# A change to a kernel

A Trainium2 kernel in Tile for eight cores. Each change is traced through the code before it is run; then its result is given, and at the end why.

## The inputs

From the reference program:

~~~python
D_MODEL = 1024
BATCH = 1
SEQ = 1024
DEPTH = 1
GRID_W = 64
HEAD_DIM = 64
N_HEADS_DIL = 8
N_HEADS_NA = 8
WIDTH_DIL = N_HEADS_DIL * HEAD_DIM
WIDTH_NA = N_HEADS_NA * HEAD_DIM
DIL_PATTERNS = ((128, 1), (512, 4), (2048, 16))
QUERY_BLOCK = 64
NA_ROWS_MAX = 8
NA_COLS = 16
T5_BUCKETS = 32
T5_MAX_DISTANCE = 1024
D_FF = 2816
CONV_WIDTH = 3
RMS_EPS = 1e-6
IN_SPLITS = (WIDTH_DIL, WIDTH_DIL, WIDTH_DIL, WIDTH_NA, WIDTH_NA, WIDTH_NA, D_MODEL, D_MODEL)
IN_COLS = sum(IN_SPLITS)
kernel_name = "hybrid_dilated_neighbourhood_gated_encoder"
_drawn_inputs = setup_float32
def setup_float32(seed: int = 0) -> dict:
    key = jax.random.key(0)
    ks = jax.random.split(key, 20)
    f32 = jnp.float32
    nrm = lambda k, shape, s: (jax.random.normal(k, shape, f32) * s)
    return {
        "x": nrm(ks[0], (BATCH, SEQ, D_MODEL), 1.0),
        "c": nrm(ks[1], (BATCH, D_MODEL), 1.0),
        "w_ada": nrm(ks[2], (DEPTH, D_MODEL, 6 * D_MODEL), D_MODEL ** -0.5),
        "b_ada": nrm(ks[3], (DEPTH, 6 * D_MODEL), 0.02),
        "g_mix": 1.0 + nrm(ks[4], (DEPTH, D_MODEL), 0.02),
        "w_in": nrm(ks[5], (DEPTH, D_MODEL, IN_COLS), D_MODEL ** -0.5),
        "rel_bias": nrm(ks[6], (T5_BUCKETS, N_HEADS_DIL), 0.5),
        "na_rpb": nrm(ks[7], (DEPTH, N_HEADS_NA, 2 * NA_ROWS_MAX - 1, 2 * NA_COLS - 1), 0.5),
        "w_branch_dil": nrm(ks[8], (DEPTH, WIDTH_DIL, D_MODEL), WIDTH_DIL ** -0.5),
        "w_branch_na": nrm(ks[9], (DEPTH, WIDTH_NA, D_MODEL), WIDTH_NA ** -0.5),
        "w_out": nrm(ks[10], (DEPTH, D_MODEL, D_MODEL), D_MODEL ** -0.5),
        "g_ffn": 1.0 + nrm(ks[11], (DEPTH, D_MODEL), 0.02),
        "w_up": nrm(ks[12], (DEPTH, D_MODEL, 2 * D_FF), D_MODEL ** -0.5),
        "conv_w": nrm(ks[13], (DEPTH, CONV_WIDTH, 2 * D_FF), CONV_WIDTH ** -0.5),
        "conv_b": nrm(ks[14], (DEPTH, 2 * D_FF), 0.01),
        "w_down": nrm(ks[15], (DEPTH, D_FF, D_MODEL), D_FF ** -0.5),
        "g_final": 1.0 + nrm(ks[16], (D_MODEL,), 0.02),
    }
def setup_float32(seed=0):
    import zlib
    import numpy as np
    out = dict(_drawn_inputs(seed))
    spreads = {}
    factors = {'g_mix': 8.0, 'g_ffn': 4.053, 'conv_b': 21.502, 'g_final': 8.289}
    for name, (base, spread) in spreads.items():
        noise = np.random.default_rng([zlib.crc32(name.encode()), seed]).standard_normal(out[name].shape)
        drawn = base * np.exp(spread * noise) if base else spread * noise
        out[name] = __import__('jax').numpy.asarray(drawn.astype(out[name].dtype))
    for name, factor in factors.items():
        out[name] = (out[name] * factor).astype(out[name].dtype)
    return out
def setup_inputs():
    return {k: jnp.asarray(v).astype(jnp.bfloat16) for k, v in setup_float32(0).items()}
~~~

## The kernel

This version passes the check below. Parts that the changes do not touch are left out, as marked.

~~~python
import math
import numpy as np
import concourse.bass as bass
import concourse.tile as tile
from concourse import mybir
from concourse.libnrt import PhysicalAddress, get_dma_mask_from_physical, logical_to_physical_core_id
DT = mybir.dt
BF = DT.bfloat16
F32 = DT.float32
F32R = DT.float32r
ALU = mybir.AluOpType
AF = mybir.ActivationFunctionType
AX = mybir.AxisListType
ET = mybir.EngineType
# ... lines 15 to 37 left out
def _consts():
# ... lines 39 to 56 left out
    out["identb"] = ident.astype(b)
    out["flip"] = np.ascontiguousarray(ident[::-1]).astype(b)
# ... lines 59 to 70 left out
    for qg in range(2):
        row = 8 * qg + qr
        start = np.clip(row - 4, 0, 8)
        kr = np.arange(12) + (0 if qg == 0 else 4)
        rm[:, qg] = np.where((kr[None] >= start[:, None]) & (kr[None] < start[:, None] + 8), 0.0, NEG)
    cm = np.zeros((128, 3, 32), np.float32)
    for i, (q0, k0) in enumerate(((0, 0), (16, 8), (48, 32))):
        col = q0 + qc
        start = np.clip(col - 8, 0, 48)
        kc = k0 + np.arange(32)
# ... lines 81 to 87 left out
    res["cbf"] = np.concatenate(
        [out["identb"], out["flip"], out["namask"], out["selT"].reshape(128, 512)], 1
# ... lines 90 to 94 left out
def kernel(tc, ins, outs):
    nc = tc.nc
    V, A, G, P, S = nc.vector, nc.scalar, nc.gpsimd, nc.tensor, nc.sync
# ... lines 98 to 109 left out
    pid_a = A.partition_id()
    par_a = A.snap(pid_a % 2)
    par_g = G.snap(G.partition_id() % 2)
    es = ExitStack()
    with es:
        W = es.enter_context(tc.sbuf_pool(name="W", bufs=1))
        D = es.enter_context(tc.tile_pool(name="D", bufs=1, space=bass.MemoryType.DRAM))
        PS = es.enter_context(tc.psum_pool(name="PS", bufs=1))
        def psA(shape, dtype, name):
            return PS.tile(shape, dtype, name=name, tag="A", bufs=5)
        def psB(shape, dtype, name):
            return PS.tile(shape, dtype, name=name, tag="A", bufs=5)
        def psG(shape, dtype, name):
            return PS.tile(shape, dtype, name=name, tag="G", bufs=1)
        def psO(shape, dtype, name):
            return PS.tile(shape, dtype, name=name, tag="O", bufs=2)
# ... lines 126 to 135 left out
        A.activation(warm[:, 0:1], epst[0:1, :], AF.Tanh)
        def inv_rms(dst, parts, n):
            V.tensor_reduce(parts[:, n : n + 1], parts[:, 0:n], axis=AX.X, op=ALU.add)
            A.activation(dst[:], parts[:, n : n + 1], AF.Sqrt, scale=1.0 / 1024, bias=epst[:])
            V.reciprocal(dst[:], dst[:])
# ... lines 141 to 149 left out
        phA = tc.alloc_tile_pool(name="phA", bufs=1)
        vec = W.tile([24, 128], BF, name="vec")
        A.dma_start(out=vec[0:8, :], in_=ins["c"][0].rearrange("(k p) -> k p", p=128))
        cbf = W.tile([128, 888], BF, name="cbf")
        A.dma_start(out=cbf[:], in_=C["cbf"][:, :])
        identb, flipb, namask = cbf[:, 0:128], cbf[:, 128:256], cbf[:, 256:376]
        selT = cbf[:, 376:888].rearrange("p (r q) -> p r q", r=4)
        wa1 = W.tile([128, 8, 256], BF, name="wa1", tag="wa")
        for k in range(0, 8, 4):
            S.dma_start(
                out=wa1[:, k : k + 4, :],
                in_=w_ada[128 * k : 128 * k + 512, bass.ds(pid_s * 256, 256)].rearrange("(k p) c -> p k c", p=128),
            )
        badar = phA.tile([1, 768], BF, name="badar")
        S.dma_start(out=badar[:, 0:256], in_=ins["b_ada"][:, bass.ds(pid_s * 256, 256)])
# ... lines 165 to 179 left out
        G.memset(relb[32:34, :], 1.0)
        rp0 = W.tile([24, 64], BF, name="rp0")
        G.memset(rp0[:], 0.0)
        G.dma_start(out=rp0[4:19, 16:47], in_=ins["na_rpb"][0, 0])
        G.dma_start(out=relb[0:32, :], in_=ins["rel_bias"][:, :])
        onehot = phA.tile([34, N1 + N2], BF, name="onehot", tag="tb")
        G.dma_start(out=onehot[:], in_=C["onehot"][:, :])
        rscr = D.tile([24, 64], BF, name="rscr")
        G.dma_start(out=rscr[:], in_=rp0[:])
# ... lines 189 to 193 left out
        ones1 = W.tile([1, 2], BF, name="ones1")
        V.memset(ones1[:, 0:1], 1.0)
        V.memset(ones1[:, 1:2], 0.0)
        onesf = W.tile([128, 128], F32, name="onesf")
        V.memset(onesf[:], 1.0)
        def colvec(i, name):
            pv_ = psB([128, 8 * i], BF, "pv" + name)
            P.transpose(pv_[:], vec[0 : 8 * i, :], identb[0 : 8 * i, 0 : 8 * i])
            cv_ = W.tile([128, 8 * i], F32, name="cv" + name)
            V.tensor_copy(cv_[:], pv_[:])
            return cv_
        colc = colvec(1, "c")
        th = W.tile([128, 8], F32, name="th")
        A.activation(th[:], colc[:], AF.Tanh, scale=0.5)
        thc = W.tile([128, 8], F32, name="thc")
        V.scalar_tensor_tensor(thc[:], th[:], 1.0, colc[:], op0=ALU.add, op1=ALU.mult)
# ... lines 210 to 230 stand in the diff
                d = r ^ k
                send(c1, n1, arm, r, d, ada1[:, 2 * r : 2 * r + 2], ada1s[:], c1.sems[0], c1.sems[3])
        c1.wait_inc(c1.sems[0], 96, acquire=[ada1[:]], expected_ns=2000)
        V.tensor_copy(xt[0:1, 3, 0:1], ada1s[0:1, 0:1])
        colg = colvec(3, "g")
        S.dma_start(out=xt[:, 3, :], in_=x_d[384:512, :])
        S.dma_start(out=cf32[:, 0:128], in_=C["cf32"][:, 0:128])
        load_wq((2, 3, 4, 5))
        for t in range(4, 8):
            S.dma_start(out=xt[:, t, :], in_=x_d[128 * t : 128 * t + 128, :])
        S.dma_start(out=cf32[:, 128:644], in_=C["cf32"][:, 128:644])
        S.dma_start(out=xown[:], in_=x_d[bass.ds(pid_s * 128, 128), :])
        S.dma_start(out=badar[:, 256:768], in_=ins["b_ada"][:, bass.ds(pid_s * 512 + 2048, 512)])
# ... lines 244 to 253 left out
                in_=ins["conv_b"][0, bass.ds(off, 1408)].rearrange("(f p) -> f p", p=128),
            )
        hmk = W.tile([128, 2], F32, name="hmk")
        S.dma_start(out=hmk[:], in_=C["halomask"][bass.ds(pid_s, 1), :].to_broadcast([128, 2]))
        G.dma_start(
            out=Zf[:], in_=_ap(rscr[:], 0, [[64, 8], [1, 16], [1, 1024]]),
        )
        brow = phA.tile([1, N1 + N2], BF, name="brow", tag="ta")
        for i, (a0, n) in enumerate(((0, N1), (N1, N2))):
            pb = psB([1, n], F32, f"pbr{i}")
            P.matmul(pb[:], lhsT=relb[:], rhs=onehot[:, a0 : a0 + n], start=True, stop=True)
# ... lines 265 to 271 stand in the diff
        )
        xT = W.tile([128, 8, 1024], F32R, name="xT", tag="big2")
        ss = W.tile([128, 9], F32, name="ss")
        rstd = W.tile([128, 9], F32, name="rstd")
        P1 = phA.tile([128, 8, 256], BF, name="P1")
        rstdb = phA.tile([128, 1024], F32, name="rstdb", tag="t4")
        def square_sum(src, col, on_act):
            if on_act:
                A.activation(P1[:, 0:4, :].rearrange("p a b -> p (a b)"), src, AF.Square, accum_out=ss[:, col : col + 1])
            else:
                V.tensor_tensor_reduce(
                    P1[:, 4:8, :].rearrange("p a b -> p (a b)"), src, src, scale=1.0, scalar=0.0, op0=ALU.mult, op1=ALU.add,
                    accum_out=ss[:, col : col + 1],
                )
        def stats(lo, hi, name):
            A.activation(ss[:, lo:hi], ss[:, lo:hi], AF.Sqrt, scale=1.0 / 1024, bias=epst[:])
            V.reciprocal(rstd[:, lo:hi], ss[:, lo:hi])
        def transpose_x(h):
            for kp in range(4):
                pt = psA([128, 2, 512], BF, f"ptx{h}_{kp}")
                for kk in range(2):
                    k = 2 * kp + kk
                    for q in range(4):
                        P.transpose(
                            pt[:, kk, 128 * q : 128 * q + 128], xt[:, 4 * h + q, 128 * k : 128 * k + 128], identb
                        )
                dst = xT[:, 2 * kp : 2 * kp + 2, 512 * h : 512 * h + 512]
                if kp % 2 == 0:
                    A.copy(dst, pt[:])
                else:
                    V.tensor_copy(dst, pt[:])
# ... lines 303 to 309 left out
        def spread_rstd(h):
            pr = psB([128, 512], F32, f"pr{h}")
            for q in range(4):
                P.matmul(
                    pr[:, 128 * q : 128 * q + 128],
                    lhsT=rstd[:, 4 * h + q : 4 * h + q + 1].to_broadcast([128, 128]), rhs=identf, start=True, stop=True,
                )
            A.copy(rstdb[:, 512 * h : 512 * h + 512], pr[:])
        V.tensor_copy(P1[0:1, 0, 0:1], siluc[0:1, 0, 0:1])
        A.activation(warm[:, 2:3], siluc[0:1, 0, 0:1], AF.Sqrt, scale=0.0)
# ... lines 320 to 322 left out
        V.scalar_tensor_tensor(aco[:], ada1[:, 8:16], 1.0, colg[:, 8:16], op0=ALU.add, op1=ALU.mult)
        wqr = W.tile([128, 8, 384], F32R, name="wqr", tag="bwA")
        def fold(ct, e):
            for kh in range(2):
                ks, cs_ = slice(4 * kh, 4 * kh + 4), slice(128 * ct, 128 * ct + 128)
                e.tensor_tensor(
                    wqr[:, ks, cs_], wqb[:, ks, cs_], aco[:, ks].unsqueeze(2).to_broadcast([128, 4, 128]), op=ALU.mult
                )
        fold(0, V)
        fold(1, G)
# ... lines 333 to 337 left out
        qT = phA.tile([128, 1024], F32R, name="qT")
        kT = phA.tile([128, 1024], F32R, name="kT")
        vT = phA.tile([128, 1024], BF, name="vT")
        bq = W.tile([128, 3], F32, name="bq")
        def qkv(h, ct):
            sl = slice(512 * h, 512 * h + 512)
            pq = psB([128, 512], F32, f"pq{h}{ct}")
            for k in range(8):
                P.matmul(
                    pq[:], lhsT=wqr[:, k, 128 * ct : 128 * ct + 128], rhs=xT[:, k, sl],
                    start=(k == 0), stop=(k == 7),
                )
            if h == 0 and ct == 0:
                spread_rstd(0)
                pbq = psO([128, 3, 2], F32, "pbq")
                for c_ in range(3):
                    for k in range(8):
                        P.matmul(
                            pbq[:, c_, :], lhsT=wqb[:, k, 128 * c_ : 128 * c_ + 128], rhs=bhl[:, k, :],
                            start=(k == 0), stop=(k == 7), skip_group_check=True,
# ... lines 358 to 363 stand in the diff
                A.activation(qT[0:64, sl], tq[0:64, :], AF.Identity, scale=0.125, bias=bq[0:64, 0:1])
                A.activation(
                    qT[64:128, sl].rearrange("d (b r c) -> d r b c", b=4, c=16),
                    tq[64:128, :].rearrange("d (r b c) -> d r b c", b=4, c=16), AF.Identity, scale=0.125,
                    bias=bq[64:128, 0:1],
                )
            else:
                A.activation((kT if ct == 1 else vT)[:, sl], tq[:], AF.Identity, bias=bq[:, ct : ct + 1])
        qkv(0, 0)
        qkv(0, 1)
        token_squares(1)
        transpose_x(1)
        token_stats(1)
# ... lines 377 to 383 stand in the diff
            (Zf[:, 0:512], 512, Z[:, 0:8, :].rearrange("p a b -> p (a b)")),
            (Zf[:, 512:1024], 512, Z[:, 8:16, :].rearrange("p a b -> p (a b)")),
        )
        def flip_bias(i):
            src, n, dst = flips[i]
            pfl = psB([128, n], F32, f"pfl{i}")
            P.matmul(pfl[:], lhsT=flipb, rhs=src, start=True, stop=True)
            A.copy(dst, pfl[:])
        xho = phA.tile([128, 1024], BF, name="xho", tag="xh")
        V.tensor_scalar(xho[:], xown[:], rstd[:, 8:9], None, op0=ALU.mult)
        pxo = psB([128, 8, 128], BF, "pxo")
        for k in range(8):
            P.transpose(pxo[:, k, :], xho[:, 128 * k : 128 * k + 128], identb)
        hown = phA.tile([128, 8, 128], BF, name="hown")
        for k in range(8):
            V.tensor_scalar(
                hown[:, k, :], pxo[:, k, :], aco[:, k : k + 1], ada1[:, k : k + 1], op0=ALU.mult, op1=ALU.add
            )
        flip_bias(0)
        qkv(1, 0)
        qkv(1, 1)
        for i in range(1, 4):
            flip_bias(i)
        nab = phA.tile([128, 2, 3, 12, 32], BF, name="nab")
        for qg in range(2):
            e0 = 4 if qg == 0 else 0
            eng = G
            for ci, sh in enumerate((0, -8, -16)):
                dst = nab[:, qg, ci, :, :]
                eng.tensor_tensor(
                    dst, Z[:, e0 : e0 + 12, 16 + sh : 48 + sh],
                    namask[:, 12 * qg : 12 * qg + 12].unsqueeze(2).to_broadcast([128, 12, 32]), op=ALU.add,
                )
                eng.tensor_tensor(
                    dst, dst,
                    namask[:, 24 + 32 * ci : 56 + 32 * ci].unsqueeze(1).to_broadcast([128, 12, 32]), op=ALU.add,
# ... lines 420 to 427 left out
        wa2 = W.tile([128, 8, 512], BF, name="wa2", tag="wa")
        S.dma_start(
            out=wa2[:], in_=w_ada[:, bass.ds(pid_s * 512 + 2048, 512)].rearrange("(k p) c -> p k c", p=128)
# ... lines 431 to 438 left out
        for i, nm_ in enumerate(("w_branch_dil", "w_branch_na")):
# ... lines 440 to 442 left out
                    in_=ins[nm_][0, 128 * k : 128 * k + 256, :].rearrange("(k p) c -> p k c", p=128),
                )
        tg = W.tile([128, 16, 128], BF, name="tg")
        gate_ps = {}
        def gate_step(c):
            q, j = c // 4, c % 4
            if j == 0:
                gate_ps[q] = psG([128, 4, 128], F32, f"pg{q}")
            pg = gate_ps[q]
            for k in range(8):
                P.matmul(
# ... lines 454 to 461 stand in the diff
        cv = W.tile([128, 88], F32, name="cv")
        V.tensor_copy(cv[:], pcv[:])
        Vd = phA.tile([128, 19, 64], BF, name="Vd", tag="tc")
        Vn = phA.tile([128, 16, 64], BF, name="Vn", tag="tb")
        starts = [0, 128] + [64 + 128 * i for i in range(7)] + [768, 896]
        vN = phA.tile([128, 4, 16, 32], BF, name="vN", tag="t4")
        def v_dil():
            pvd = psB([128, 16, 64], BF, "pvd")
            for i, k0 in enumerate(starts):
                P.transpose(pvd[:, i, :], vT[0:64, k0 : k0 + 128], identb[0:64, 0:64])
            V.tensor_copy(Vd[:, 0:11, :], pvd[:, 0:11, :])
            pvc = psB([128, 16, 64], BF, "pvc")
            for i in range(8):
                r, kb = i // 2, i % 2
                P.transpose(
                    pvc[:, i, :], vT[0:64, :].rearrange("d (l r) -> d r l", r=4)[:, r, 128 * kb : 128 * kb + 128],
                    identb[0:64, 0:64],
                )
            V.tensor_copy(Vd[:, 11:19, :], pvc[:, 0:8, :])
        def v_na():
            for cb, c0 in enumerate((0, 8, 24, 32)):
                G.tensor_copy(
                    vN[64:128, cb, :, :], vT[64:128, :].rearrange("d (r c) -> d r c", c=64)[:, :, c0 : c0 + 32]
                )
        def v_na2():
            pvn = psB([128, 16, 64], BF, "pvn")
            for i in range(16):
                g_, cb = i // 4, i % 4
                P.transpose(
                    pvn[:, i, :], vN[64:128, cb, 4 * g_ : 4 * g_ + 4, :].rearrange("d r c -> d (r c)"),
                    identb[64:128, 64:128],
                )
            V.tensor_copy(Vn[:], pvn[:])
        nm = W.tile([128, 24], F32, name="nm")
        ll = W.tile([128, 24], F32, name="ll")
        P2 = phA.tile([128, 8, 256], BF, name="P2")
        Pn = phA.tile([128, 8, 384], BF, name="Pn", tag="td")
        def softmax_piece(ps_ap, bias_ap, dst, col, n):
            sb = phA.tile([128, n], F32, name=f"sb{col}", tag="sb", bufs=4)
            V.tensor_tensor_reduce(
                sb[:], ps_ap, bias_ap, scale=-1.0, scalar=3.0e38, op0=ALU.add, op1=ALU.min,
                accum_out=nm[:, col : col + 1],
            )
            A.activation(
# ... lines 506 to 691 stand in the diff
            for k in range(8):
                d = r ^ k
                for br in range(2):
                    send(
# ... lines 696 to 703 stand in the diff
        a2 = W.tile([128, 8], F32, name="a2")
        V.scalar_tensor_tensor(a2[:], ada2[:, 16:24], 1.0, colg[:, 16:24], op0=ALU.add, op1=ALU.mult)
        par_ = psB([32, 128], F32, "par_")
        P.transpose(par_[:], ada2[:], identf)
        arow = W.tile([32, 128], BF, name="arow")
        V.tensor_copy(arow[:], par_[:])
        gscr = D.tile([32, 128], BF, name="gscr")
        G.dma_start(out=gscr[:], in_=arow[:])
        phA.release()
        cc_stack.close()
        ph3 = tc.alloc_tile_pool(name="ph3", bufs=1)
# ... lines 715 to 723 left out
        for i in range(2):
            G.dma_start(out=gb[:, i, :], in_=_ap(gscr[:], 24 * 128 * i, [[0, 128], [1, 1024]]))
        wup = W.tile([128, 8, 2, 1408], BF, name="wup", tag="big2")
        def load_up(f0, f1, gate):
            cs_ = slice(128 * f0, 128 * f1)
            V.tensor_copy(wup[0:1, 0, 0, 128 * f0 : 128 * f0 + 1], gate)
            for k in range(0, 8, 4):
                for hf in range(2):
                    S.dma_start(
                        out=wup[:, k : k + 4, hf, cs_],
                        in_=w_up[
                            128 * k : 128 * k + 512, bass.ds(par_s * 1408 + (2816 * hf + 128 * f0), 128 * (f1 - f0))
# ... lines 736 to 740 left out
        G.dma_start(out=gfb[:], in_=_ap(ins["g_final"][:], 0, [[0, 128], [1, 1024]]))
        mg = ph3.tile([128, 8, 128], BF, name="mg")
        for q in range(2):
            py = []
            for br in range(2):
                pp = psA([128, 4, 128], F32, f"py{q}{br}")
                for j in range(4):
                    c = 4 * q + j
                    for k in range(4):
                        P.matmul(
                            pp[:, j, :], lhsT=wb[:, 4 * br + k, 128 * c : 128 * c + 128], rhs=oall[:, 4 * br + k, :],
                            start=(k == 0), stop=(k == 3), skip_group_check=True,
                        )
                py.append(pp)
            ma = ph3.tile([128, 512], BF, name=f"ma{q}", tag="ma")
            mb = ph3.tile([128, 512], BF, name=f"mb{q}", tag="mb")
            for br, mm in ((0, ma), (1, mb)):
                V.scalar_tensor_tensor(
                    mm[:], tg[:, 8 * br + 4 * q : 8 * br + 4 * q + 4, :].rearrange("p a b -> p (a b)"), 1.0,
                    py[br][:].rearrange("p a b -> p (a b)"), op0=ALU.add, op1=ALU.mult,
                )
            V.tensor_tensor(mg[:, 4 * q : 4 * q + 4, :].rearrange("p a b -> p (a b)"), ma[:], mb[:], op=ALU.add)
        A.activation(warm[:, 1:2], mg[0:1, 0, 0:1], AF.Sqrt, scale=0.0)
# ... lines 764 to 766 left out
        for q in range(2):
            sl = slice(512 * q, 512 * q + 512)
            pw = psB([128, 512], F32, f"pw{q}")
            for k in range(8):
                P.matmul(pw[:], lhsT=mg[:, k, :], rhs=wo[:, k, sl], start=(k == 0), stop=(k == 7))
            for i, (c0, c1_) in enumerate(((0, 512),) if q == 0 else ((0, 256), (256, 512))):
                sp, n_ = slice(512 * q + c0, 512 * q + c1_), c1_ - c0
                V.scalar_tensor_tensor(x2[:, sp], pw[:, c0:c1_], 0.5, gb[:, 0, sp], op0=ALU.mult, op1=ALU.mult)
                V.tensor_tensor(x2[:, sp], x2[:, sp], xown[:, sp], op=ALU.add)
                jk = ph3.tile([128, 512], BF, name=f"jq{q}{i}", tag="jk")
                A.activation(jk[:, 0:n_], x2[:, sp], AF.Square, accum_out=s2[:, q + i : q + i + 1])
                G.tensor_copy(x2b[:, sp], x2[:, sp])
# ... lines 779 to 781 left out
        V.tensor_scalar(dg2[:], identb, r2[:], None, op0=ALU.mult)
        h2own = ph3.tile([128, 8, 130], BF, name="h2own")
        for e_ in (0, 129):
            G.memset(h2own[:, :, e_ : e_ + 1], 0.0)
        for q in range(2):
            ph = psA([128, 4, 128], F32, f"ph{q}")
            for j in range(4):
                c = 4 * q + j
                P.matmul(ph[:, j, :], lhsT=x2b[:, 128 * c : 128 * c + 128], rhs=dg2[:], start=True, stop=True)
            for j in range(4):
                c = 4 * q + j
                if c % 2 == 0:
                    A.activation(
                        h2own[:, c, 1:129], ph[:, j, :], AF.Identity,
                        bias=ada2[:, 8 + c : 9 + c], scale=a2[:, c : c + 1],
                    )
                else:
                    V.tensor_scalar(
                        h2own[:, c, 1:129], ph[:, j, :], a2[:, c : c + 1],
                        ada2[:, 8 + c : 9 + c], op0=ALU.mult, op1=ALU.add,
                    )
        A.activation(warm[:, 2:3], r2[0:1, :], AF.Gelu_apprx_tanh)
        hs = ph3.tile([128, 2, 8], BF, name="hs")
        for i, tk in enumerate((1, 128)):
            V.tensor_scalar(
                hs[:, i, :], h2own[:, :, tk], hmk[:, i : i + 1], None, op0=ALU.mult
            )
        for arm in tc.SwitchCoreId([ET.Pool], n=128):
# ... lines 810 to 814 left out
        V.tensor_copy(h2all[:, bass.ds(par_v, 1), :, :], h2own[:].unsqueeze(1))
# ... lines 816 to 835 left out
        for f in range(11):
            res = []
            for hf in range(2):
                pu = (psA if hf == 0 else psB)([128, 2, 130], F32, f"pu{f}{hf}")
                for k in range(8):
                    P.matmul(
# ... lines 842 to 844 left out
                y = ph3.tile([128, 2, 128], F32, name=f"y{f}{hf}", tag="y", bufs=4)
                ci = 44 * hf + f
                A.activation(
                    y[:], pu[:, :, 1:129], AF.Identity, scale=cv[:, ci + 11 : ci + 12], bias=cv[:, ci + 33 : ci + 34]
                )
                V.scalar_tensor_tensor(y[:], pu[:, :, 0:128], cv[:, ci : ci + 1], y[:], op0=ALU.mult, op1=ALU.add)
                V.scalar_tensor_tensor(y[:], pu[:, :, 2:130], cv[:, ci + 22 : ci + 23], y[:], op0=ALU.mult, op1=ALU.add)
                res.append(y)
            ge = ph3.tile([128, 2, 128], F32, name=f"ge{f}", tag="ge", bufs=2)
            A.activation(ge[:], res[1][:], AF.Gelu_apprx_tanh)
            V.tensor_tensor(
                act[:, :, f, :], ge[:], res[0][:], op=ALU.mult,
            )
            G.tensor_copy(aown[:, f, :].unsqueeze(1), act[:, bass.ds(par_g, 1), f, :])
        for arm in tc.SwitchCoreId([ET.Pool], n=128):
# ... lines 860 to 864 left out
        pd = [psO([128, 512], F32, f"pd{q}") for q in range(2)]
        for half in range(2):
            for q in range(2):
                for kt in range(11 * half, 11 * half + 11):
                    lhs = aown[:, kt, :] if kt < 11 else apeer[:, kt - 11, :]
                    P.matmul(
                        pd[q][:], lhsT=lhs, rhs=wdn[:, kt, 512 * q : 512 * q + 512], start=(kt == 0), stop=(kt == 21),
                        skip_group_check=True,
                    )
        A.activation(warm[:, 3:4], act[0:1, 0, 10, 0:1], AF.Sqrt, scale=0.0)
        x3g = ph3.tile([128, 1024], F32, name="x3g")
        pieces = ((0, 512), (512, 768), (768, 1024))
        for i, (c0, c1_) in enumerate(pieces):
            sl = slice(c0, c1_)
            V.tensor_tensor(x3[:, sl], pd[c0 // 512][:, c0 % 512 : c0 % 512 + c1_ - c0], gb[:, 1, sl], op=ALU.mult)
# ... lines 880 to 888 left out
        for arm in tc.SwitchCoreId([ET.Pool, ET.SP], n=128):
            r = arm.logical % 8
            for q in range(2):
                sl = slice(512 * q, 512 * q + 512)
                if r != 0:
                    send(c2, n2, arm, r, 0, fin[:, r - 1, sl], fo[:, sl], c2.sems[3 + q], c2.sems[5])
                else:
                    c2.wait_inc(c2.sems[3 + q], 80, acquire=[fin[:, :, sl]], expected_ns=2000)
# ... lines 897 to 900 left out
~~~

## The check

Each version is built for the chip and then run in the instruction-level simulator with its race detector on. The run must end, and the outputs must be finite and agree with the reference within bounds. A version can fail by a data race, a semaphore race, a deadlock, NaN or inf, wrong values, a read of memory that it has not written, or a refusal by the build. The simulator fills memory that was never written with NaN and refuses most reads of bytes that still belong to an earlier tile. Tile gives a tile its slot at its first write; tiles of one tag take their slots in the order in which the code first writes them, while other ready work may be reordered; a deadlock over slots is found when the kernel is built.

## Change 1, to the kernel above

~~~diff
--- before.py
+++ after.py
@@ -210,21 +210,23 @@
         siluc = W.tile([128, 8, 2], BF, name="siluc")
         V.tensor_scalar(siluc[:, :, 0], thc[:], 0.5, None, op0=ALU.mult)
         V.scalar_tensor_tensor(siluc[:, :, 1], thc[:], 0.5, siluc[:, :, 0], op0=ALU.mult, op1=ALU.subtract)
-        def ada_part(wt, nb, b0, dst, name):
-            pa_ = psB([128, nb, 2], F32, name)
-            for i in range(nb):
-                for k in range(8):
-                    P.matmul(
-                        pa_[:, i, :], lhsT=wt[:, k, 128 * i : 128 * i + 128], rhs=siluc[:, k, :],
-                        start=(k == 0), stop=False, skip_group_check=True,
-                    )
+        def ada_columns(pa_, wt, i, b0):
+            for k in range(8):
                 P.matmul(
-                    pa_[:, i, :], lhsT=badar[0:1, b0 + 128 * i : b0 + 128 * i + 128], rhs=ones1[:],
-                    start=False, stop=True, skip_group_check=True,
-                )
+                    pa_[:, i, :], lhsT=wt[:, k, 128 * i : 128 * i + 128], rhs=siluc[:, k, :],
+                    start=(k == 0), stop=False, skip_group_check=True,
+                )
+            P.matmul(
+                pa_[:, i, :], lhsT=badar[0:1, b0 + 128 * i : b0 + 128 * i + 128], rhs=ones1[:],
+                start=False, stop=True, skip_group_check=True,
+            )
+        def ada_sum(pa_, dst):
             V.tensor_reduce(dst[:], pa_[:], axis=AX.X, op=ALU.add)
         ada1s = W.tile([128, 2], F32, name="ada1s")
-        ada_part(wa1, 2, 0, ada1s, "pa1")
+        pa1 = psB([128, 2, 2], F32, "pa1")
+        for i in range(2):
+            ada_columns(pa1, wa1, i, 0)
+        ada_sum(pa1, ada1s)
         for arm in tc.SwitchCoreId([ET.Pool], n=128):
             r = arm.logical % 8
             for k in range(8):
@@ -265,7 +267,7 @@
             A.copy(brow[:, a0 : a0 + n], pb[:])
         scr = D.tile([1, N1 + N2], BF, name="scr")
         G.dma_start(out=scr[:], in_=brow[:])
-        skew = phA.tile([128, 896], BF, name="skew")
+        skew = phA.tile([128, 896], BF, name="skew", tag="sk")
         G.dma_start(out=skew[:, 0:384], in_=_ap(scr[:], 0, [[1, 128], [1, 384]]))
         G.dma_start(
             out=skew[:, 384:896].rearrange("p (b u) -> p b u", b=2), in_=_ap(scr[:], N1 + 128, [[1, 128], [-128, 2], [1, 256]])
@@ -358,6 +360,11 @@
                         )
                 V.tensor_reduce(bq[:], pbq[:], axis=AX.X, op=ALU.add)
                 V.tensor_scalar(bq[:, 0:1], bq[:, 0:1], 0.125, None, op0=ALU.mult)
+            if ct == 2:
+                return pq
+            qkv_evac(h, ct, pq)
+        def qkv_evac(h, ct, pq):
+            sl = slice(512 * h, 512 * h + 512)
             tq = phA.tile([128, 512], F32, name=f"tq{h}{ct}", tag="sb", bufs=4)
             V.tensor_tensor(tq[:], pq[:], rstdb[:, sl], op=ALU.mult)
             if ct == 0:
@@ -377,7 +384,7 @@
         spread_rstd(1)
         b1 = phA.tile([128, 384], BF, name="b1")
         b2 = phA.tile([128, 2, 256], BF, name="b2")
-        Z = phA.tile([128, 16, 64], BF, name="Z")
+        Z = phA.tile([128, 16, 64], BF, name="Z", tag="tz")
         flips = (
             (skew[:, 0:384], 384, b1[:]),
             (skew[:, 384:896], 512, b2[:].rearrange("p a b -> p (a b)")),
@@ -454,8 +461,8 @@
                     pg[:, j, :], lhsT=wg[:, k, 128 * c : 128 * c + 128], rhs=hown[:, k, :],
                     start=(k == 0), stop=(k == 7), skip_group_check=True,
                 )
-            if j == 3:
-                A.activation(tg[:, 4 * q : 4 * q + 4, :], pg[:], AF.Tanh, scale=0.5)
+        def gate_tanh(q):
+            A.activation(tg[:, 4 * q : 4 * q + 4, :], gate_ps[q][:], AF.Tanh, scale=0.5)
         ada2s = W.tile([128, 4], F32, name="ada2s")
         pcv = psB([128, 88], BF, "pcv")
         P.transpose(pcv[:], cvr[:], identb[0:88, 0:88])
@@ -506,186 +513,255 @@
                 dst, sb[:], AF.Exp, scale=-1.0, bias=nm[:, col : col + 1], accum_out=ll[:, col : col + 1]
             )
         k0s = [0] + [128 * t - 64 for t in range(1, 7)] + [768]
-        for tp in range(4):
-            ps_ = psA([128, 2, 256], F32, f"s1_{tp}")
+        q4 = qT[0:64, :].rearrange("d (l r) -> d r l", r=4)
+        k4 = kT[0:64, :].rearrange("d (l r) -> d r l", r=4)
+        sc = {}
+        def mm_1(tp):
+            ps_ = sc["1", tp] = psA([128, 2, 256], F32, f"s1_{tp}")
             for j in range(2):
                 t = 2 * tp + j
                 P.matmul(
                     ps_[:, j, :], lhsT=qT[0:64, 128 * t : 128 * t + 128], rhs=kT[0:64, k0s[t] : k0s[t] + 256],
                     start=True, stop=True,
                 )
+        def sm_1(tp):
             for j in range(2):
                 t = 2 * tp + j
                 u0 = k0s[t] - 128 * t + 64 + 64
-                softmax_piece(ps_[:, j, :], b1[:, u0 : u0 + 256], P1[:, t, :], t, 256)
-            if tp == 1:
-                qkv(0, 2)
-            if tp == 3:
-                qkv(1, 2)
-        q4 = qT[0:64, :].rearrange("d (l r) -> d r l", r=4)
-        k4 = kT[0:64, :].rearrange("d (l r) -> d r l", r=4)
-        for r in range(4):
-            ps_ = psA([128, 2, 256], F32, f"s2_{r}")
+                softmax_piece(sc["1", tp][:, j, :], b1[:, u0 : u0 + 256], P1[:, t, :], t, 256)
+        def mm_2(r):
+            ps_ = sc["2", r] = psA([128, 2, 256], F32, f"s2_{r}")
             for qb in range(2):
                 P.matmul(
                     ps_[:, qb, :], lhsT=q4[:, r, 128 * qb : 128 * qb + 128], rhs=k4[:, r, :], start=True, stop=True
                 )
+        def sm_2(r):
             for qb in range(2):
-                softmax_piece(ps_[:, qb, :], b2[:, qb, :], P2[:, 2 * r + qb, :], 8 + 2 * r + qb, 256)
-            gate_step(r)
-        v_na()
-        v_dil()
+                softmax_piece(sc["2", r][:, qb, :], b2[:, qb, :], P2[:, 2 * r + qb, :], 8 + 2 * r + qb, 256)
         kn = kT[64:128, :].rearrange("d (r c) -> d r c", c=64)
         rn = phA.tile([128, 8], F32, name="rn")
-        def na_scores(b):
+        def mm_n(b):
             qg, cb = b // 4, b % 4
             c0 = (0, 8, 24, 32)[cb]
-            ci = (0, 1, 1, 2)[cb]
-            ps_ = psA([128, 12, 32], F32, f"s3_{b}")
+            ps_ = sc["n", b] = psA([128, 12, 32], F32, f"s3_{b}")
             P.matmul(
                 ps_[:], lhsT=qT[64:128, 128 * b : 128 * b + 128],
                 rhs=kn[:, 4 * qg : 4 * qg + 12, c0 : c0 + 32], start=True, stop=True,
             )
+        def sm_n(b):
+            qg, ci = b // 4, (0, 1, 1, 2)[b % 4]
             softmax_piece(
-                ps_[:].rearrange("p a b -> p (a b)"), nab[:, qg, ci, :, :].rearrange("p a b -> p (a b)"),
+                sc["n", b][:].rearrange("p a b -> p (a b)"), nab[:, qg, ci, :, :].rearrange("p a b -> p (a b)"),
                 Pn[:, b, :], 16 + b, 384,
             )
-            V.reciprocal(rn[:, b : b + 1], ll[:, 16 + b : 17 + b])
-        O = [psO([128, 512], F32, f"O{i}") for i in range(2)]
         started = set()
-        def pv(half, lo, cols_ap, lhsT, rhs):
+        def put(half, lo, cols_ap, lhsT):
             key = (half, lo)
             P.matmul(
-                cols_ap, lhsT=lhsT, rhs=rhs, start=key not in started, stop=True, skip_group_check=True,
+                cols_ap, lhsT=lhsT, rhs=identb, start=key not in started, stop=True, skip_group_check=True,
             )
             started.add(key)
-        diags = {}
-        dga = phA.tile([128, 8, 128], BF, name="dga", tag="xh")
-        dgc = phA.tile([128, 8, 128], BF, name="dgc", tag="ta")
-        def diag(fac, key):
-            if key not in diags:
-                if key[0] == "n":
-                    dg = phA.tile([128, 128], BF, name=f"dg{key}", tag="dg", bufs=7)[:]
-                elif key[0] == "a":
-                    dg = dga[:, int(key[1:]), :]
-                else:
-                    dg = dgc[:, 2 * int(key[1]) + int(key[2]), :]
-                (G if key[0] == "n" else V).tensor_scalar(dg, identb, fac, None, op0=ALU.mult)
-                diags[key] = dg
-            return diags[key]
-        def flip(pieces, idx):
-            n = len(pieces)
-            pt = psB([128, 4, 128], F32, f"pt{idx}")
-            for j, (pap, fac, nmz) in enumerate(pieces):
-                dg = diag(fac, nmz)
-                P.matmul(pt[:, j, :], lhsT=pap, rhs=dg, start=True, stop=True)
-            sbt = phA.tile([128, 4, 128], BF, name=f"sbt{idx}", tag="sbt", bufs=4)
-            if idx % 2 == 0:
-                V.tensor_copy(sbt[:, 0:n, :], pt[:, 0:n, :])
+        units = [("1", t) for t in range(4)] + [("2", r) for r in range(4)] + [("n", b) for b in range(8)]
+        flipped, sbts, acc = {}, {}, {}
+        def mm(i):
+            kind, t = units[i]
+            {"1": mm_1, "2": mm_2, "n": mm_n}[kind](t)
+        def sm(i):
+            kind, t = units[i]
+            {"1": sm_1, "2": sm_2, "n": sm_n}[kind](t)
+        def flip(i):
+            kind, t = units[i]
+            if kind == "n":
+                pieces = [Pn[:, t, 128 * g : 128 * g + 128] for g in range(3)]
             else:
-                A.copy(sbt[:, 0:n, :], pt[:, 0:n, :])
-            return sbt
-        on = [O[i][64:128, :].rearrange("d (r c) -> d r c", c=64) for i in range(2)]
-        def na_pv(b):
-            qg, cb = b // 4, b % 4
-            sbt = flip([(Pn[:, b, 128 * kg : 128 * kg + 128], rn[:, b : b + 1], f"n{b}") for kg in range(3)], b)
-            for kg in range(3):
-                pv(qg, 64, on[qg][:, :, 16 * cb : 16 * cb + 16], Vn[:, 4 * (qg + kg) + cb, :], sbt[:, kg, :])
-        def dil1_pv(tp):
-            pieces = []
-            for j in range(2):
-                t = 2 * tp + j
-                for u in range(2):
-                    pieces.append((P1[:, t, 128 * u : 128 * u + 128], f1[:, t : t + 1], f"a{t}"))
-            sbt = flip(pieces, 8 + tp)
-            for j in range(2):
-                t = 2 * tp + j
-                for u in range(2):
-                    vi = starts.index(k0s[t] + 128 * u) if t in (0, 7) else 2 + (k0s[t] + 128 * u - 64) // 128
-                    pv(t // 4, 0, O[t // 4][0:64, 128 * (t % 4) : 128 * (t % 4) + 128], Vd[:, vi, :], sbt[:, 2 * j + u, :])
-        def dil2_pv(r):
-            pieces = []
-            for qb in range(2):
-                for kb in range(2):
-                    pieces.append(
-                        (P2[:, 2 * r + qb, 128 * kb : 128 * kb + 128], f2[:, 2 * r + qb : 2 * r + qb + 1], f"c{r}{qb}")
-                    )
-            sbt = flip(pieces, 12 + r)
-            for qb in range(2):
-                for kb in range(2):
-                    pv(
-                        qb, 0, O[qb][0:64, :].rearrange("d (l r) -> d r l", r=4)[:, r, :],
-                        Vd[:, 11 + 2 * r + kb, :], sbt[:, 2 * qb + kb, :],
-                    )
-        for b in range(4):
-            na_scores(b)
-            if b == 1:
-                ada_part(wa2, 4, 256, ada2s, "pa2")
-            gate_step(4 + b)
-            if b == 3:
-                v_na2()
-        with tc.high_priority():
-            C2 = phA.tile([128, 4, 2, 8], F32, name="C2")
+                pieces = [
+                    (P1 if kind == "1" else P2)[:, 2 * t + j, 128 * u : 128 * u + 128] for j in range(2) for u in range(2)
+                ]
+            pt = flipped[i] = psB([128, 4, 128], BF, f"pt{i}")
+            for j, piece in enumerate(pieces):
+                P.transpose(pt[:, j, :], piece, identb)
+        def copy(i):
+            n = 3 if units[i][0] == "n" else 4
+            sbts[i] = phA.tile([128, 4, 128], BF, name=f"sbt{i}", tag="sbt", bufs=6)
+            if i in on_act:
+                A.copy(sbts[i][:, 0:n, :], flipped[i][:, 0:n, :])
+            else:
+                V.tensor_copy(sbts[i][:, 0:n, :], flipped[i][:, 0:n, :])
+        on_act = {12, 14}
+        def pv(i):
+            kind, t = units[i]
+            if kind not in acc:
+                acc[kind] = psO([128, 8, 64], F32, "acc" + kind)
+            if kind == "n":
+                qg, cb = t // 4, t % 4
+                jobs = [(t, g, 3, Vn[:, 4 * (qg + g) + cb, :], g) for g in range(3)]
+            elif kind == "1":
+                jobs = []
+                for j in range(2):
+                    tt = 2 * t + j
+                    for u in range(2):
+                        k0 = k0s[tt] + 128 * u
+                        vi = starts.index(k0) if tt in (0, 7) else 2 + (k0 - 64) // 128
+                        jobs.append((tt, u, 2, Vd[:, vi, :], 2 * j + u))
+            else:
+                jobs = [
+                    (2 * t + qb, kb, 2, Vd[:, 11 + 2 * t + kb, :], 2 * qb + kb) for qb in range(2) for kb in range(2)
+                ]
+            for row, k, n, v_, j in jobs:
+                P.matmul(
+                    acc[kind][:, row, :], lhsT=sbts[i][:, j, :], rhs=v_, start=(k == 0), stop=(k == n - 1),
+                    skip_group_check=True,
+                )
+        O1r = phA.tile([128, 8, 64], F32, name="O1r", tag="xh")
+        Od = phA.tile([128, 2, 8, 64], BF, name="Od", tag="tz")
+        On = phA.tile([128, 8, 64], BF, name="On", tag="sk")
+        C2 = phA.tile([128, 4, 2, 8], F32, name="C2")
+        m2l2 = phA.tile([128, 16], F32, name="m2l2")
+        nM = phA.tile([128, 8], F32, name="nM")
+        dd = phA.tile([128, 16], F32, name="dd")
+        ee = phA.tile([128, 16], F32, name="ee")
+        la = phA.tile([128, 16], F32, name="la")
+        rL = phA.tile([128, 8], F32, name="rL")
+        f1 = phA.tile([128, 8], F32, name="f1")
+        f2n = phA.tile([128, 8], BF, name="f2n")
+        f2g = phA.tile([128, 4, 2, 4], F32, name="f2g")
+        f2 = phA.tile([128, 8], F32, name="f2")
+        oT = phA.tile([128, 1024], BF, name="oT", tag="ta")
+        held = {}
+        def merge_a():
             for w_, srcv in ((0, nm), (1, ll)):
                 V.tensor_tensor(
                     C2[:, :, w_, :].rearrange("p r (q g) -> p r q g", g=4),
                     srcv[:, 8:16].rearrange("p (r q) -> p r q", q=2).unsqueeze(3).to_broadcast([128, 4, 2, 4]),
                     gmask.unsqueeze(1).unsqueeze(1).to_broadcast([128, 4, 2, 4]), op=ALU.mult,
                 )
-            pm = psB([128, 16], F32, "pm")
+            pm = held["pm"] = psB([128, 16], F32, "pm")
             for r in range(4):
                 P.matmul(
                     pm[:], lhsT=sel[:, r, :], rhs=C2[:, r, :, :].rearrange("p a b -> p (a b)"),
                     start=(r == 0), stop=(r == 3),
                 )
-            m2l2 = phA.tile([128, 16], F32, name="m2l2")
-            V.tensor_copy(m2l2[:], pm[:])
-            nM = phA.tile([128, 8], F32, name="nM")
+        def merge_b():
+            V.tensor_copy(m2l2[:], held["pm"][:])
             V.tensor_tensor(nM[:], nm[:, 0:8], m2l2[:, 0:8], op=ALU.min)
-            dd = phA.tile([128, 16], F32, name="dd")
             V.tensor_tensor(dd[:, 0:8], nM[:], nm[:, 0:8], op=ALU.subtract)
             V.tensor_tensor(dd[:, 8:16], nM[:], m2l2[:, 0:8], op=ALU.subtract)
-            ee = phA.tile([128, 16], F32, name="ee")
             A.activation(ee[:], dd[:], AF.Exp)
-            la = phA.tile([128, 16], F32, name="la")
+        def merge_c():
             V.tensor_tensor(la[:, 0:8], ee[:, 0:8], ll[:, 0:8], op=ALU.mult)
             V.tensor_tensor(la[:, 8:16], ee[:, 8:16], m2l2[:, 8:16], op=ALU.mult)
-            rL = phA.tile([128, 8], F32, name="rL")
             V.tensor_tensor(rL[:], la[:, 0:8], la[:, 8:16], op=ALU.add)
             V.reciprocal(rL[:], rL[:])
-            f1 = phA.tile([128, 8], F32, name="f1")
+            V.tensor_tensor(f2n[:], ee[:, 8:16], rL[:], op=ALU.mult)
             V.tensor_tensor(f1[:], ee[:, 0:8], rL[:], op=ALU.mult)
-            f2n = phA.tile([128, 8], BF, name="f2n")
-            V.tensor_tensor(f2n[:], ee[:, 8:16], rL[:], op=ALU.mult)
-            pf = psB([128, 4, 8], F32, "pf")
+            pf = held["pf"] = psB([128, 4, 8], F32, "pf")
             for r in range(4):
                 P.matmul(pf[:, r, :], lhsT=selT[:, r, :], rhs=f2n[:], start=True, stop=True)
-            f2g = phA.tile([128, 4, 2, 4], F32, name="f2g")
+        def scale_rows(eng, dst, src, fac, lo, hi):
+            eng.tensor_tensor(
+                dst[:, lo:hi, :], src[:, lo:hi, :], fac[:, lo:hi].unsqueeze(2).to_broadcast([128, hi - lo, 64]),
+                op=ALU.mult,
+            )
+        def merge_d():
             V.tensor_tensor(
-                f2g[:], pf[:].rearrange("p r (q g) -> p r q g", g=4),
+                f2g[:], held["pf"][:].rearrange("p r (q g) -> p r q g", g=4),
                 gmask.unsqueeze(1).unsqueeze(1).to_broadcast([128, 4, 2, 4]), op=ALU.mult,
             )
-            f2 = phA.tile([128, 8], F32, name="f2")
             V.tensor_reduce(f2[:].rearrange("p (r q) -> p r q", q=2), f2g[:], axis=AX.X, op=ALU.add)
-        for b in range(4, 8):
-            na_scores(b)
-            if b >= 6:
-                dil1_pv(b - 6)
-        dil1_pv(2)
-        dil1_pv(3)
-        for b in range(4):
-            na_pv(2 * b)
-            dil2_pv(b)
-            na_pv(2 * b + 1)
+            scale_rows(G, Od[:, 0, :, :], O1r, f1, 0, 8)
+            scale_rows(V, Od[:, 1, :, :], acc["2"], f2, 0, 8)
+        def put_dil():
+            held["O"] = [psO([128, 512], F32, "O0"), psB([128, 512], F32, "O1")]
+            for t in range(8):
+                put(t // 4, 0, held["O"][t // 4][0:64, 128 * (t % 4) : 128 * (t % 4) + 128], Od[:, 0, t, :])
+            for qb in range(2):
+                for r in range(4):
+                    put(
+                        qb, 0, held["O"][qb][0:64, :].rearrange("d (l r) -> d r l", r=4)[:, r, :], Od[:, 1, 2 * r + qb, :]
+                    )
+        def put_na(qg):
+            V.reciprocal(rn[:, 4 * qg : 4 * qg + 4], ll[:, 16 + 4 * qg : 20 + 4 * qg])
+            scale_rows(V, On, acc["n"], rn, 4 * qg, 4 * qg + 4)
+            on = held["O"][qg][64:128, :].rearrange("d (r c) -> d r c", c=64)
+            for cb in range(4):
+                put(qg, 64, on[:, :, 16 * cb : 16 * cb + 16], On[:, 4 * qg + cb, :])
+            (A.copy if qg == 0 else V.tensor_copy)(oT[:, 512 * qg : 512 * qg + 512], held["O"][qg][:])
+        def do_ada2():
+            pa2 = psB([128, 4, 2], F32, "pa2")
+            for i in range(4):
+                ada_columns(pa2, wa2, i, 256)
+            ada_sum(pa2, ada2s)
+        manual = tc.manual_schedule(engines={ET.PE, ET.DVE, ET.Activation})
+        manual.__enter__()
+        mm(0)
+        mm(1)
+        mm(2)
+        sm(0)
+        sm(1)
+        pv0 = qkv(0, 2)
+        sm(2)
+        flip(0)
+        mm(3)
+        qkv_evac(0, 2, pv0)
+        pv1 = qkv(1, 2)
+        flip(1)
+        copy(0)
+        sm(3)
+        qkv_evac(1, 2, pv1)
+        v_na()
+        mm(4)
+        copy(1)
+        sm(4)
+        flip(2)
+        mm(5)
+        copy(2)
+        v_dil()
+        flip(3)
+        gate_step(0)
+        for i in range(5, 19):
+            if i + 1 < 16:
+                mm(i + 1)
+            if i >= 6 and i - 2 < 16:
+                flip(i - 2)
+            if i < 16:
+                sm(i)
+            if i - 2 < 16:
+                copy(i - 2)
+            if i == 8:
+                merge_a()
+            if i == 9:
+                merge_b()
+                v_na2()
+            if i == 10:
+                merge_c()
+            if i == 11:
+                merge_d()
+            if i == 12:
+                do_ada2()
+            if i == 13:
+                put_dil()
+            for j in {5: (0,), 6: (1, 2), 7: (3,)}.get(i, (i - 3,) if 8 <= i <= 18 else ()):
+                pv(j)
+            if i == 7:
+                A.copy(O1r[:], acc["1"][:])
+            if 6 <= i <= 14:
+                gate_step(i - 5)
+                if (i - 5) % 4 == 3:
+                    gate_tanh((i - 5) // 4)
+            if i == 15:
+                put_na(0)
+        put_na(1)
+        for c in range(10, 16):
+            gate_step(c)
+            if c % 4 == 3:
+                gate_tanh(c // 4)
+        manual.__exit__(None, None, None)
         for arm in tc.SwitchCoreId([ET.Pool], n=128):
             r = arm.logical % 8
             for k in range(8):
                 d = r ^ k
                 send(c1, n1, arm, r, d, ada2[:, 4 * r : 4 * r + 4], ada2s[:], c1.sems[1], c1.sems[3])
         c1.wait_inc(c1.sems[1], 96, acquire=[ada2[:]], expected_ns=2000)
-        oT = phA.tile([128, 1024], BF, name="oT", tag="ta")
-        V.tensor_copy(oT[:, 0:512], O[0][:])
-        A.copy(oT[:, 512:1024], O[1][:])
         for arm in tc.SwitchCoreId([ET.Pool], n=128):
             r = arm.logical % 8
             p0 = 64 * (r % 2)
@@ -696,8 +772,6 @@
                         c1, n1, arm, r, d, oall[p0 : p0 + 64, 4 * br + r // 2, :],
                         oT[64 * br : 64 * br + 64, 128 * d : 128 * d + 128], c1.sems[2], c1.sems[3],
                     )
-        for c in range(8, 16):
-            gate_step(c)
         c1.wait_inc(c1.sems[2], 192, acquire=[oall[:]], expected_ns=2000)
         assert len(set(n1)) == 1
         c1.wait_inc(c1.sems[3], n1[0], acquire_for_writing=[oT[:], ada1s[:], ada2s[:]], block_collective=True)
~~~

### Trace

1. Hunks in order.
 - Hunk 1: `ada_part` is split into `ada_columns` and `ada_sum`. `pa1` is one tag "A" tile `[128, 2, 2]`.
 - Hunks 2 and 4: `skew` gets tag "sk" and `Z` gets tag "tz".
 - Hunk 3: `qkv` returns `pq` for `ct == 2`, and the evacuation moves to `qkv_evac`.
 - Hunk 5: `gate_tanh` is split from `gate_step`.
 - Hunk 6: attention becomes 16 `units` with `mm`, `sm`, `flip`, `copy`, `pv`. There are accumulators `acc1`, `acc2`, `accn` and then `O0` in tag "O" (two banks), `O1` in tag "A" (five), and `sbt` with 6 slots. New SBUF tiles reuse tags xh, tz, sk and ta. The order on PE, DVE and Activation is fixed by `manual_schedule`.
 - Hunk 7: the late `gate_step(8..15)` loop and the old `oT` copies go away.

2. Hunk 1. For `i` in 0, 1, eight matmuls with `start=(k == 0)` and one bias matmul run per column pair, the same as before. `ada_sum` reduces `[128, 2, 2]` into `[128, 2]`. For `pa2` four columns with `b0` 256 reduce into `ada2s [128, 4]`. Each group closes before the next `start` clears the bank's bits, so no partial sum is lost.

3. Hunk 3. Is `pq` for `ct == 2` always evacuated? `pv0 = qkv(0, 2)` is followed by `qkv_evac(0, 2, pv0)`, and `pv1` likewise. For `ct` 0 and 1 the call `qkv_evac(h, ct, pq)` stands at the end of `qkv`, after `spread_rstd(0)` and `bq` for the first. Both halves of `vT` are written before `v_na()`.

4. Hunks 2 and 4, tag reuse. `O1r` is 512 × 4 = 2048 bytes, the size of `xho` (1024 × 2). `Od` is 2 × 8 × 64 × 2 = 2048 bytes, as is `Z`. `On` is 1024 bytes against 1792 for `skew`. The readers of `xho` (`pxo`), of `Z` (`nab`) and of `skew` (`flip_bias(0)`, `flip_bias(1)`) all stand before the manual block, so every slot can be released before its new writer.

5. Tag "A" under the fixed order: can five slots run out?
 - Start: `mm(0..2)` gives 3 live. After `sm(0)`, `sm(1)` one is left; `pq02` makes 2; `sm(2)` makes 1; `pt0` and `s1_3` make 3; `qkv_evac` makes 2; `pq12` and `pt1` make 4. `copy(0)`, `sm(3)` and the evacuation leave `pt1`.
 - Middle, i = 9: live are s9, s10, `pt7` and `pm`, so 4; `sm(9)`, `copy(7)` and `merge_b` release three before `v_na2` takes one.
 - i = 11: `pf`, s11, s12, `pt9` are 4, and `merge_d` frees `pf`.
 - From i = 13: `O1` stays, beside s13, s14 and `pt11`, which is 4 before `sm(13)`.
 The slots do not run out.

6. Tag "G": `gate_step(0)` opens quarter 0, steps 1, 2, 3 run at i = 6, 7, 8, and `gate_tanh(0)` follows at i = 8. Step 4 opens the next at i = 9. `gate_tanh(1)` follows step 7 at i = 12 and step 8 opens at i = 13. The rest, 10 to 15, have a tanh at 11 and at 15, so one bank suffices.

7. The `pv` schedule, by hand: `{5: (0,), 6: (1, 2), 7: (3,)}.get(i, (i - 3,) if 8 <= i <= 18 else ())`.
 - i = 5: unit 0. i = 6: units 1 and 2. i = 7: unit 3.
 - i = 8: the dictionary has no 8, so `(i - 3,)` gives unit 5.
 - i = 9: 6. i = 10: 7. i = 11: 8. i = 18: 15.
 The list is 0, 1, 2, 3, 5, 6, ..., 15. Is unit 4 issued somewhere else? No `pv` call stands outside this loop. `flip(4)` and `copy(4)` run at i = 6, so `sbts[4]` is written and never read.

8. What unit 4 owns. `units[4]` is `("2", 0)`. Its jobs are `(2 * t + qb, kb, 2, ...)` with t = 0, hence rows 0 and 1 of `acc["2"]`, columns 0 to 127 of that bank. Units 5, 6 and 7 write rows 2-3, 4-5 and 6-7. No other line writes `acc["2"]`, and no memset covers it.

9. Who reads those rows? `merge_d` at i = 11 runs `scale_rows(V, Od[:, 1, :, :], acc["2"], f2, 0, 8)`, which reads rows 0 to 7. So 128 fp32 columns per partition are read with no write by this tile. Could a `start=True` of unit 5 fill them? The Trainium skill's PSUM page says `first_mm` clears only the bits over the bank, and bytes that the matmul does not write keep their old data. They stay unwritten.

10. What lies in those bytes? Printed tag "O" tiles before it are `pbq` (`[128, 3, 2]`, 24 bytes) and `acc1`. `acc2` therefore stands either on the bank of `pbq`, with 24 stale bytes and the rest never written as far as the printed lines show, or on the bank of `acc1`, full of an earlier tile's data. Either case is a read of bytes that `acc2` never wrote, on every core.

11. Tag "O" for a cycle that would be met at build. `acc1` opens at i = 5 and is released by `A.copy(O1r[:], acc["1"][:])` at i = 7, after `pv(3)`. `acc2` opens at i = 8 and its last reader is at i = 11. `accn` opens at i = 11 in a free bank. `O0` opens at i = 13, after `acc2` is done. No cycle arises. The `sbt` ring of 6 holds at most units 0 to 3 and 4 before the first readers, and the reader-less `sbt4` is released after its own write.

12. Operand legality. `P.transpose` writes bf16 into a bf16 `pt`, with unit step and 128 columns, so pairs are aligned. GpSimd's `scale_rows` reads `O1r` and `f1`, both in SBUF. Each VectorE product has only one PSUM input. In `put`, halves at partitions 0-63 and 64-127 are different quadrants, and each has its own first `start`. `accn` rows 0-3 come from units 8 to 11, done by i = 14, before `put_na(0)` at i = 15. No refusal is seen.

13. Hunk 7. `oT` is written by both `put_na` calls before the sends, and `c1.wait_inc(c1.sems[3], ...)` still acquires it for writing. The moved gates finish before `tg` is used. The send counts do not change.

14. Weighing. The certain fault is the missing unit 4: `merge_d` reads rows 0 and 1 of `acc["2"]` that nothing wrote. It is met at that VectorE read, before any NaN or wrong value could travel through `Od` to the output. No deadlock or refusal precedes it in the printed lines. The forecast is a read of unwritten memory or of another tile's bytes, with NaN as the less likely label.

Verdict before the run: it reads memory that it has not written, or goes out of bounds (chance of passing: 3 in 100).

### Result

The version read memory that it had not written, or went out of bounds.

~~~text
concourse.bass_interp.WorkerFailure: Worker process crashed during simulation: 1 (exit code 1), 2 (exit code 1), 3 (exit code 1), 4 (exit code 1), 5 (exit code 1), 6 (exit code 1), 7 (exit code 1), 8 (exit code 1)
Worker 1 raised RuntimeError: Attempt to read data for psum tensor acc2_1793 (id: 51) accessed memory that's potentially conflicting with
- pbq_1343 (line 125, id: 12)
(The other workers' errors are in this exception's `raised`, and on stderr.)
~~~

## Trying a fix

Steps 7 to 10 found this fault. `acc2_1793` in the message is the tile they name, and `pbq_1343` shows that it took the bank of `pbq`, the first of step 10's two cases. A repair must issue `pv(4)` after `copy(4)` and before `merge_d`; the schedule's entry for `i` = 8 does that.

~~~diff
--- before.py
+++ after.py
@@ -741,5 +741,5 @@
             if i == 13:
                 put_dil()
-            for j in {5: (0,), 6: (1, 2), 7: (3,)}.get(i, (i - 3,) if 8 <= i <= 18 else ()):
+            for j in {5: (0,), 6: (1, 2), 7: (3,), 8: (4, 5)}.get(i, (i - 3,) if 9 <= i <= 18 else ()):
                 pv(j)
             if i == 7:
~~~

All sixteen units now reach `pv` once, and units 4 to 7 fill rows 0 to 7 of `acc["2"]` by i = 10, before `merge_d` at i = 11. At i = 8 only `sbt` tiles 4, 5 and 6 are live of six slots, and no tag "O" tile is added. What remains is that the first fault may have hidden another, in the fixed order, in left-out lines or in the new normalisation after the products; the printed arithmetic shows none. Chance of passing: 87 in 100.

The patched version passed the check.

The run confirms that `8: (4, 5)` removes the read of unwritten rows and that no other fault stops this version in the check; it was not run on a chip. The patch cures the fault and gives up nothing of the change. By the printed order `7: (3, 4)` would do as well: `copy(4)` runs at i = 6, and tag "O" has its second bank for `acc2`.

## Why change 1 failed

The deciding rule is the stated check's: most reads of bytes that still belong to an earlier tile are refused, and this VectorE read of `acc2` is one of them. Before the change, `for b in range(4)` called `dil2_pv(b)` for each residue, so the old schedule left none out.

A chip would be harmed (not run). The Trainium skill's PSUM page states that bytes which a matmul does not write keep their old data, so `Od` would take stale values in place of unit 4's attention.

The trace in hindsight. The forecast was right, by the right cause; steps 7 to 10 decided it.

Step 1 is false in placing the removal of the old `oT` copies in hunk 7: they go in hunk 6, and hunk 7 removes only the late `gate_step` loop. Nothing later rests on it except the heading of step 13, whose conclusion holds.

Step 5 is false in "`O1` stays, beside s13, s14 and `pt11`, which is 4 before `sm(13)`". `put_dil()` follows `sm(i)` and `copy(i - 2)` in trip 13, so `O1` joins only s14 there; four (`O1`, s14, s15, `pt12`) are live in trip 14, before `sm(14)`. Its conclusion holds.

Step 11 is false in "units 0 to 3 and 4 before the first readers": `pv(0)` at i = 5 precedes `copy(4)` at i = 6, so four are held, units 0 to 3. In the patched version `sbt4` has a reader, and the ring of six still suffices.

To carry over. When a loop over units is replaced by a hand-written software pipeline with an irregular start, write out the list of units each stage receives, and check that every row of an accumulator has a writer before the read that covers all rows.
